# A change to a kernel

A Trainium2 kernel in Tile. Each change is traced through the code before it is run; then its result is given, and at the end why.

## The inputs

From the reference program:

~~~python
D_MODEL = 2048
BATCH = 1
SEQ = 256
DEPTH = 1
HEAD_DIM = 64
Q_BLOCK = 128
RMS_EPS = 1e-6
MASK_VALUE = -1e30
ALIBI_MAX_EXP = 8.0
FOX_HEADS = 7
NSA_HEADS = 8
NSA_KV_GROUPS = 2
NSA_CMP_LEN = 32
NSA_CMP_STRIDE = 16
NSA_SEL_BLOCK = 64
NSA_TOP_N = 16
NSA_WINDOW = 512
NSA_FORCE_SCORE = 1e4
DIL_CONFIGS = ((128, 1), (512, 4), (2048, 16))
DIL_HEADS_PER_GROUP = 3
DIL_HEADS = DIL_HEADS_PER_GROUP * len(DIL_CONFIGS)
DIFF_HEADS = 4
DIFF_QK_DIM = 64
DIFF_V_DIM = 2 * DIFF_QK_DIM
MIX_WIDTH = (FOX_HEADS + NSA_HEADS + DIL_HEADS) * HEAD_DIM + DIFF_HEADS * DIFF_V_DIM
D_FF = ((8 * D_MODEL + 3 * 256 - 1) // (3 * 256)) * 256
NSA_KV = NSA_KV_GROUPS * HEAD_DIM
N_IN = sum(w for _, w in IN_SPLITS)
CHUNK = 64
N_MEM = 256
NORM_EPS = 1e-6
NEG_INF = -1e30
A_HEADS = 8
A_HEAD_DIM = 128
A_WIDTH = A_HEADS * A_HEAD_DIM
A_LEFT_CHUNKS = 8
A_BAND = (A_LEFT_CHUNKS + 1) * CHUNK
REL_CLIP = 128
B_HEADS = 16
B_HEAD_DIM = 64
B_WIDTH = B_HEADS * B_HEAD_DIM
DECAY_LORA = 64
def setup_inputs(seed=0):
    out = dict(first_inputs(seed))
    for name, value in second_inputs(seed + 1).items():
        if name != "x":
            out[name + "_2"] = value
    return out
def setup_inputs(seed=0):
    import zlib
    import numpy as np
    out = dict(_drawn_inputs(seed))
    spreads = {}
    factors = {'norm_mix_g': 8.0,
     'norm_ffn_g': 7.757,
     'fox_f_bias': 3.138,
     'nsa_cmp_pos': 6.67,
     'diff_lambda': 3.861,
     'diff_subln_g': 8.0,
     'a_q_g_2': 8.0,
     'a_k_g_2': 8.0,
     'b_mu_w_2': 64.0,
     'b_k_k_2': 64.0,
     'b_k_a_2': 11.862,
     'b_ln_b_2': 22.434,
     'mem_norm_g_2': 8.0,
     'c_q_g_2': 8.0,
     'c_k_g_2': 8.0,
     'a_rel_bias_2': 8.0,
     'b_w2_2': 5.679,
     'b_ln_w_2': 4.788}
    for name, (base, spread) in spreads.items():
        noise = np.random.default_rng([zlib.crc32(name.encode()), seed]).standard_normal(out[name].shape)
        drawn = base * np.exp(spread * noise) if base else spread * noise
        out[name] = jnp.asarray(drawn.astype(out[name].dtype))
    for name, factor in factors.items():
        out[name] = (out[name] * factor).astype(out[name].dtype)
    return out
~~~

## The kernel

This version passes the check below. Parts that the changes do not touch are left out, as marked.

~~~python
import heapq
from collections import deque
from contextlib import ExitStack
import numpy as np
import concourse.bass as bass
import concourse.tile as tile
from concourse import mybir
from concourse._compat import with_exitstack
F32 = mybir.dt.float32
F32R = mybir.dt.float32r
AF = mybir.ActivationFunctionType
OP = mybir.AluOpType
AX = mybir.AxisListType
PSUM = bass.MemoryType.PSUM
D = 2048
S = 256
NT = D // 128
N_IN = 5919
D_FF = 5632
N2 = 16512
NEG = -1e30
EM05 = float(np.exp(-0.5))
FOX_Q, FOX_K, FOX_V = 0, 448, 896
NSA_Q, CMP_K, CMP_V, SLC_K, SLC_V, WIN_K, WIN_V = 1351, 1863, 1991, 2119, 2247, 2375, 2503
DIL_Q, DIL_K, DIL_V = 2655, 3231, 3807
DIF_Q, DIF_K, DIF_V = 4383, 4895, 5407
def shape_constants():
    p = np.arange(128)[:, None]
    c = np.arange(256)[None, :]
    dist = (128 + p - c).astype(np.float32)
    causal = dist >= 0
    def table(slope, ok):
        return np.where(ok, -np.float32(slope) * dist, np.float32(NEG)).astype(np.float32)
    def slopes(n):
        return (2.0 ** (-8.0 * np.arange(1, n + 1) / n)).astype(np.float32)
    tabs = [table(0.0, causal)]
    tabs += [table(s, causal) for s in slopes(8)]
    for h, s in enumerate(slopes(9)):
        win, dil = ((128, 1), (512, 4), (2048, 16))[h // 3]
        tabs.append(table(s, causal & (dist % dil == 0) & (dist <= win)))
    tabs += [table(s, causal) for s in slopes(4)]
    tabs = np.stack(tabs)
    i = np.arange(128)
    s64, c64 = i % 64, i // 64
    cons = {}
    cons["ident"] = np.eye(128)
    cons["ones"] = np.ones((128, 128))
    cons["bones"] = (c64[:, None] == c64[None, :])
    cons["anti"] = np.eye(128)[::-1]
    same = c64[:, None] == c64[None, :]
    incl = same & (s64[:, None] <= s64[None, :])
    excl = same & (s64[:, None] < s64[None, :])
    cons["tri2"] = -EM05 * np.concatenate([incl, excl], 1)
    cons["trif"] = (i[:, None] <= i[None, :])
    t64 = np.arange(64)
    cons["gmask"] = np.concatenate([s64[:, None] < t64[None, :], s64[:, None] <= t64[None, :]], 1)
    lm = []
    for b in (16, 32):
        lm.append((s64[:, None] // (2 * b) == t64[None, :] // (2 * b))
                  & (s64[:, None] // b % 2 == 0) & (t64[None, :] // b % 2 == 1))
    cons["lmask"] = np.concatenate(lm, 1)
    cons["qeye"] = np.tile(np.eye(16).reshape(1, 256), (128, 1))
    cons["amask"] = np.where((c <= 191) | (p >= 64), 0.0, NEG)
    sel = np.zeros((128, 7, 128))
    for h in range(7):
        sel[h, h] = 1.0
    cons["sel7"] = sel.reshape(128, 896)
    cons["vmask"] = (i[:, None] // 16 == np.arange(8)[None, :])
    ctab = np.full((128, 2, 8, 16), NEG)
    cm = np.zeros((128, 2, 16))
    for qt in range(2):
        tq = qt * 128 + np.arange(128)
        dc = (tq[:, None] - (np.arange(15) * 16 + 31)[None, :]).astype(np.float32)
        for h, s in enumerate(slopes(8)):
            ctab[:, qt, h, :15] = np.where(dc >= 0, -s * dc, NEG)
        cm[:, qt, :15] = dc >= 0
    cons["ctab"] = ctab.reshape(128, 256)
    cons["cmask"] = cm.reshape(128, 32)
    out, off = [], {}
    for phase in PHASES:
        cols, parts = 0, []
        for k in phase:
            v = np.asarray(cons[k], np.float32)
            off[k] = (cols, v.shape[1])
            cols += v.shape[1]
            parts.append(v)
        out.append(np.ascontiguousarray(np.concatenate(parts, 1), np.float32))
    return tabs, out, off
PHASES = (("ident", "ones", "bones", "anti"),
          ("trif", "vmask", "ctab", "cmask"),
          ("sel7",),
          ("tri2", "gmask", "lmask"),
          ("qeye", "amask"))
TABS, CONST, COFF = shape_constants()
BUFS = {"q": 14,  "dt": 6, "e": 8, "pt": 3, "tab": 3, "b2": 4, "tq": 1}
WB = {"W": 3, "Wh": 3, "Wl": 3}
WINDOW = 1000
AT = {"fox": 4, "nsa": 4, "dil": 4, "diff": 4, "pre": 4, "solve": 20, "a": 4, "c": 0}
ADA_PE = (4, 5, 6)
ADA_START = ((0, 4), (1, 5), (2, 6), (3, 7))
ADA_FIRST = 8
ADA_RATE = 4.0
RATE_MIX = 1.4
NARROW = {"start", "mixer"}
class Build:
    def __init__(self, ctx, tc, I, out):
        self.tc, self.nc, self.I, self.out = tc, tc.nc, I, out
        P = lambda name, bufs, **k: ctx.enter_context(tc.tile_pool(name=name, bufs=bufs, **k))
        self.cp = P("const", 1)
        self.wp = P("wts", 3)
        self.sp = P("slots", 54)
        self.tp = P("temps", 4)
        self.yp = P("tiny", 32)
        self.pd = P("pdense", 4, space=PSUM)
        self.pp = P("pside", 4, space=PSUM)
        self.dp = P("dram", 1, space=bass.MemoryType.DRAM)
        self.todo, self.seq = [], 0
        self.bg, self.credit, self.rate, self.chunks = deque(), 0.0, 0.0, 0
        self.C = {}
        self.at = 0
        self.active = []
        self.open = deque()
        self.last_pe = None
    def slot(self, shape=(128, 512), dt=F32):
        return self.sp.tile(list(shape), dt, name="s", tag="s")
    def tmp(self, shape=(128, 256), tag="q"):
        return self.tp.tile(list(shape), F32, name=tag, tag=tag, bufs=BUFS[tag])
    def pin(self, ins):
        self.tc.keep_in_program_order(ins)
    def tiny(self, n, p=128):
        t = self.yp.tile([128, 32], F32, name="y", tag="y")
        return t[:p, :n]
    def ps(self, name="ps"):
        return self.pp.tile([128, 512], F32, name="ps", tag="p")
    def mm(self, out, lhsT, rhs, start=True, stop=True):
        self.last_pe = self.nc.tensor.matmul(out, lhsT, rhs, start=start, stop=stop)
    def tr(self, out, in_, p0=0):
        n = in_.shape[0]
        self.last_pe = self.nc.tensor.transpose(out, in_, self.ident[p0:p0 + n, p0:p0 + n])
    def load(self, dst, src):
        self.pin(self.nc.sync.dma_start(dst, src))
    def rsqrt(self, out, x, t):
        v = self.nc.vector
        self.nc.scalar.activation(out, x, AF.Abs_reciprocal_sqrt)
        v.scalar_tensor_tensor(t, out, -0.5, out, op0=OP.mult, op1=OP.mult)
        v.tensor_tensor(t, t, x, op=OP.mult)
        v.scalar_tensor_tensor(out, t, 1.5, out, op0=OP.add, op1=OP.mult)
    def split(self, out, src):
        self.nc.scalar.copy(out[:, :256], src)
        self.nc.vector.tensor_tensor(out[:, 256:], src, out[:, :256], op=OP.subtract)
    def total(self, ps):
        if self.narrow:
            return ps[:, :256]
        t = self.tmp(tag="dt")
        self.nc.scalar.copy(t, ps[:, 256:512])
        self.nc.vector.tensor_tensor(t, ps[:, :256], t, op=OP.add)
        return t
    def comb(self, ps, out, scale=1.0):
        nc = self.nc
        if self.narrow:
            nc.scalar.activation(out, ps[:, :256], AF.Copy, scale=scale)
        elif scale == 1.0:
            t = self.tmp(tag="dt")
            nc.scalar.copy(t, ps[:, 256:512])
            nc.vector.tensor_tensor(out, ps[:, :256], t, op=OP.add)
        else:
            t = self.tmp(tag="dt")
            nc.scalar.activation(t, ps[:, 256:512], AF.Copy, scale=scale)
            nc.vector.scalar_tensor_tensor(out, ps[:, :256], scale, t, op0=OP.mult, op1=OP.add)
    def later(self, n, fn):
        self.seq += 1
        heapq.heappush(self.todo, (self.at + n, self.seq, fn))
    def begin(self, fn):
        self.active.append(fn())
        self.advance(self.active[-1])
    def advance(self, task):
        self.last_pe = None
        if next(task, self) is self:
            self.active.remove(task)
        if self.last_pe is not None:
            self.open.append((self.at, self.last_pe.ins.name))
    def step(self):
        self.at += 1
        for task in list(self.active):
            self.advance(task)
        while self.todo and self.todo[0][0] <= self.at:
            self.begin(heapq.heappop(self.todo)[2])
    def drain(self):
        while self.todo or self.active:
            self.step()
    def wait(self, ready):
        while not ready():
            yield
    def trickle(self, rate):
        self.credit += rate
        while self.credit >= 1 and self.bg:
            self.credit -= 1
            self.bg.popleft()()
        if not self.bg:
            self.credit = 0
    def settle(self, n):
        while self.chunks < n:
            self.bg.popleft()()
    def fence(self):
        ins = self.last_pe.ins
        while self.open and self.open[0][0] <= self.at - WINDOW:
            _, name = self.open.popleft()
            self.tc.add_manual_dep(
                ins, name, mybir.DependencyInfo(mybir.DependencyClass.NoSync, mybir.DependencyReason.DATA),
                reason="window")
    def piece(self, segs, k0, nk, ncols):
        nc = self.nc
        W = self.wp.tile([128, 1024], F32, name="W", bufs=WB["W"])
        Wh = self.wp.tile([128, 1024], F32R, name="Wh", bufs=WB["Wh"])
        Wl = self.wp.tile([128, 1024], F32R, name="Wl", bufs=WB["Wl"])
        Wv = W[:, :nk * ncols].rearrange("p (k c) -> p k c", k=nk)
        for c0, w, fn in segs:
            src = fn(k0, nk)
            nc.sync.dma_start(Wv[:, :, c0:c0 + w], src)
        n = nk * ncols
        nc.scalar.copy(Wh[:, :n], W[:, :n])
        nc.vector.tensor_tensor(Wl[:, :n], W[:, :n], Wh[:, :n], op=OP.subtract)
        r = lambda t: t[:, :n].rearrange("p (k c) -> p k c", k=nk)
        return r(Wh), r(Wl)
    def unit_b(self, X, segs, evacs):
        nb = len(evacs)
        K = len(X)
        ps = [self.pd.tile([128, 512], F32, name="pd", tag="pd") for _ in range(nb)]
        kp = 1024 // (128 * nb)
        for k0 in range(0, K, kp):
            nk = min(kp, K - k0)
            Wh, Wl = self.piece(segs, k0, nk, 128 * nb)
            for b in range(nb):
                for j in range(nk):
                    k = k0 + j
                    c = slice(b * 128, b * 128 + 128)
                    if self.narrow:
                        self.mm(ps[b][:, :256], Wh[:, j, c], X[k][:, :256], k == 0, False)
                        if k == 0 and b == 0:
                            self.fence()
                        self.mm(ps[b][:, :256], Wh[:, j, c], X[k][:, 256:], False, False)
                    else:
                        self.mm(ps[b], Wh[:, j, c], X[k], k == 0, False)
                        if k == 0 and b == 0:
                            self.fence()
                    self.mm(ps[b][:, :256], Wl[:, j, c], X[k][:, :256], False, k == K - 1)
            if k0 + nk == K:
                for b in range(nb):
                    evacs[b](ps[b])
            self.trickle(self.rate)
            self.step()
    def unit_a(self, X, segs, n, evac):
        K = len(X)
        ps = [self.pd.tile([128, 512], F32, name="pd", tag="pd") for _ in range(2)]
        kp = 1024 // n
        for k0 in range(0, K, kp):
            nk = min(kp, K - k0)
            Wh, Wl = self.piece(segs, k0, nk, n)
            for j in range(nk):
                k = k0 + j
                for t in range(2):
                    hi = X[k][:, t * 128:t * 128 + 128]
                    lo = X[k][:, 256 + t * 128:384 + t * 128]
                    self.mm(ps[t][:, :n], hi, Wh[:, j, :], k == 0, False)
                    if k == 0 and t == 0:
                        self.fence()
                    self.mm(ps[t][:, :n], hi, Wl[:, j, :], False, False)
                    self.mm(ps[t][:, :n], lo, Wh[:, j, :], False, k == K - 1)
            if k0 + nk == K:
                for t in range(2):
                    evac(t, ps[t][:, :n])
            self.trickle(self.rate)
            self.step()
    @staticmethod
    def cols(w, c, n, row0=0):
        return lambda k0, nk: w[row0 + k0 * 128:row0 + (k0 + nk) * 128, c:c + n].rearrange("(k p) c -> p k c", p=128)
    def setup(self):
        nc, I = self.nc, self.I
        con = self.cp.tile([128, CONST[0].shape[1]], F32, name="con")
        nc.sync.dma_start(con, I["const0"])
        self.C.update({k: con[:, o:o + n] for k, (o, n) in COFF.items() if k in PHASES[0]})
        self.ident = self.C["ident"]
        self.ones = self.C["ones"]
    def consts(self, n):
        w = CONST[n].shape[1]
        for a in range(0, w, 512):
            t = self.slot()
            b = min(a + 512, w)
            self.load(t[:, :b - a], self.I[f"const{n}"][:, a:b])
            for k in PHASES[n]:
                o, c = COFF[k]
                if a <= o < b:
                    self.C[k] = t[:, o - a:o - a + c]
    def columns(self, name, rows):
        nc = self.nc
        st = self.tmp((128, 128))
        r0 = 0
        for ap, r in rows:
            self.load(st[r0:r0 + r, :], ap)
            r0 += r
        p = self.ps()
        self.tr(p[:, :r0], st[:r0, :])
        t = self.cp.tile([128, r0], F32, name=name)
        nc.vector.tensor_copy(t, p[:, :r0])
        return t
    def ada_setup(self):
        nc = self.nc
        c = self.par[:, 0:16]
        t = self.tiny(16)
        nc.scalar.activation(t, c, AF.Tanh, scale=0.5)
        nc.vector.scalar_tensor_tensor(t, t, 1.0, c, op0=OP.add, op1=OP.mult)
        self.cact = self.cp.tile([128, 16], F32, name="cact")
        nc.vector.tensor_scalar(self.cact, t, 0.5, None, op0=OP.mult)
        self.mod = self.cp.tile([128, 96], F32, name="mod")
    def ada_queue(self, chunks, pe=()):
        for group in chunks:
            st = {n: {} for n in group}
            for k in range(16):
                for n in group:
                    self.bg.append(lambda n=n, k=k, st=st: (self.ada_row if n in pe else self.ada_piece)(n, k, st[n]))
    def ada_load(self, n, k):
        W = self.ada_tile()
        self.nc.sync.dma_start(W, self.I["ada_w"][0][k * 128:k * 128 + 128, n * 512:n * 512 + 512])
        return W
    def ada_done(self, n, p):
        self.nc.vector.tensor_tensor(self.mod[:, 4 * n:4 * n + 4], p, self.adab[:, 4 * n:4 * n + 4], op=OP.add)
        self.chunks += 1
    def ada_piece(self, n, k, st):
        nc = self.nc
        if k == 0:
            st["acc"] = self.acc[:, (n + n // 4) % 4]
        acc = st["acc"]
        W = self.ada_load(n, k)
        if k == 0:
            nc.vector.tensor_scalar(acc, W, self.cact[:, 0:1], None, op0=OP.mult)
        else:
            nc.vector.scalar_tensor_tensor(acc, W, self.cact[:, k:k + 1], acc, op0=OP.mult, op1=OP.add)
        if k == 15:
            p = self.ps()
            for j in range(4):
                self.mm(p[:, j:j + 1], acc[:, j * 128:(j + 1) * 128], self.ones[:, 0:1])
            self.ada_done(n, p[:, :4])
    def ada_row(self, n, k, st):
        if k == 0:
            st["p"] = self.ps()
        self.mm(st["p"][:1], self.cact[:, k:k + 1], self.ada_load(n, k), k == 0, k == 15)
        if k == 15:
            t = self.tmp((1, 512), tag="b2")
            self.nc.scalar.copy(t, st["p"][:1])
            p = self.ps()
            for j in range(4):
                self.mm(p[:, j:j + 1], t[:, j * 128:j * 128 + 128], self.ones[0:1, 0:1])
            self.ada_done(n, p[:, :4])
    def load_tok(self, src):
        nc = self.nc
        xs = [[None] * 4 for _ in range(2)]
        for q in range(4):
            for t in range(2):
                xs[t][q] = self.slot()
                self.load(xs[t][q], src[t * 128:(t + 1) * 128, q * 512:(q + 1) * 512])
        return xs
    def tok_rstd(self, xs):
        nc = self.nc
        r = self.tiny(2)
        a = self.tiny(8)
        for t in range(2):
            for q in range(4):
                j = self.tmp((128, 512), tag="b2")
                nc.scalar.activation(j, xs[t][q], AF.Square, accum_out=a[:, t * 4 + q:t * 4 + q + 1])
        x = self.tiny(2)
# ... lines 371 to 374 left out
    def spread(self, r):
        d = self.tmp()
        for t in range(2):
            self.nc.vector.tensor_scalar(d[:, t * 128:t * 128 + 128], self.ident, r[:, t:t + 1], None, op0=OP.mult)
        p = self.ps()[:, :256]
        self.mm(p, self.ones, d)
        o = self.slot()[:, :256]
        self.nc.vector.tensor_copy(o, p)
        return o
    def tok_transpose(self, xs, k):
        p = self.ps()
        for t in range(2):
            self.tr(p[:, t * 128:t * 128 + 128], xs[t][k // 4][:, (k % 4) * 128:(k % 4) * 128 + 128])
        return p[:, :256]
    def start(self):
        self.narrow = "start" in NARROW
        nc, I = self.nc, self.I
# ... lines 392 to 397 left out
        par = self.par
        self.acc = self.tmp((128, 4, 512), tag="tq")
        self.ada_queue(ADA_START, ADA_PE)
        self.ada_tile = self.slot
        mem = self.load_tok(I["mem_2"][0])
        self.trickle(ADA_FIRST)
        X = []
        for k in range(NT):
            p = self.tok_transpose(mem, k)
            t = self.tmp()
            nc.scalar.activation(t, p, AF.Identity, scale=par[:, 80 + k:81 + k])
            x = self.slot(dt=F32R)
            self.split(x, t)
            X.append(x)
# ... lines 412 to 435 left out
        self.ka1 = self.cp.tile([128, 8], F32, name="ka1")
        v.tensor_scalar(self.ka1, o["ka"], -1.0, 1.0, op0=OP.mult, op1=OP.add)
        self.mk_d = self.dp.tile([8, 128, 256], F32, name="mk_d")
        self.mv_d = self.dp.tile([2, 128, 1024], F32, name="mv_d")
# ... lines 440 to 461 left out
        def mv_evac(n):
            def f(t, ps):
                y = self.slot()
                nc.scalar.activation(y, ps, AF.Copy, scale=rm[:, t:t + 1])
                nc.gpsimd.dma_start(self.mv_d[t][:, n * 512:(n + 1) * 512], y)
            return f
# ... lines 468 to 480 left out
        A = self.tiny(16)
        self.X = []
        for q in range(4):
# ... lines 484 to 486 left out
            for k in range(4 * q, 4 * q + 4):
                t = self.tmp()
                nc.vector.tensor_tensor(t, self.h[k], rx, op=OP.mult)
                nc.scalar.activation(t, t, AF.Identity, scale=A[:, k:k + 1], bias=self.mod[:, k:k + 1])
                x = self.slot(dt=F32R)
                self.split(x, t)
                self.X.append(x)
        self.ada_tile = lambda: self.tmp((128, 512), tag="b2")
        self.ada_queue([(n,) for n in range(8, 24)])
        self.rate = RATE_MIX
    def scores(self, q, k, tab, fox=None):
        nc = self.nc
        p = self.ps()
        last = fox is None
        self.mm(p[:, 0:256], q[:, 128:256], k, True, last)
        if not last:
            self.mm(p[:, 0:256], fox[0], fox[1], False, True)
        self.mm(p[:, 256:384], q[:, 0:128], k[:, 0:128], True, last)
        if not last:
            self.mm(p[:, 256:384], fox[0], fox[1][:, 0:128], False, True)
        e = self.tmp((128, 384), tag="e")
        m = self.tiny(2)
        nm = self.tiny(2)
        sm = self.tiny(2)
        for a, (lo, hi, t0) in enumerate(((0, 256, 0), (256, 384, 128))):
            nc.vector.tensor_tensor_reduce(e[:, lo:hi], p[:, lo:hi], tab[:, t0:256], scale=1.0, scalar=-3e38,
                                           op0=OP.add, op1=OP.max, accum_out=m[:, a:a + 1])
        nc.vector.tensor_scalar(nm, m, -1.0, None, op0=OP.mult)
# ... lines 515 to 518 left out
    def weigh(self, e, f):
        for a, (lo, hi) in enumerate(((0, 256), (256, 384))):
            self.nc.scalar.activation(e[:, lo:hi], e[:, lo:hi], AF.Copy, scale=f[:, a:a + 1])
    def pt(self, e):
        p = self.ps()
        self.tr(p[:, 0:128], e[:, 256:384])
        self.tr(p[:, 128:256], e[:, 0:128])
        self.tr(p[:, 256:384], e[:, 128:256])
        t = self.tmp((128, 384), tag="pt")
        self.nc.scalar.copy(t, p[:, :384])
        return t
    def pv(self, o, v0, v1, t, start=True, stop=True):
        self.mm(o, v0, t[:, 0:256], start, False)
        self.mm(o[:, 128:256], v1, t[:, 256:384], False, stop)
    def table(self, n):
        t = self.tmp((128, 256), tag="tab")
        self.load(t, self.I["tabs"][n])
        return t
    def put(self, n, ps):
        t, h = n // 2, (n % 2) * 64
        if self.O[t] is None:
            self.O[t] = self.slot(dt=F32R)
        o = self.O[t][h:h + 64]
        self.nc.scalar.copy(o[:, :256], ps)
        self.nc.vector.tensor_tensor(o[:, 256:], ps, o[:, :256], op=OP.subtract)
    def recip(self, s):
        r = self.tiny(s.shape[1])
        self.nc.vector.reciprocal(r, s)
        return r
    def fox_head(self, h):
        q, k = self.hq[h], self.hk[h]
        tab = self.table(0)
        yield from self.wait(lambda: self.ncum is not None)
        e, m, sm = self.scores(q, k, tab, (self.sel7[h], self.ncum))
        self.weigh(e, self.recip(sm))
        yield
        t = self.pt(e)
        yield
        hf = (h % 2) * 64
# ... lines 558 to 595 left out
    def nsa_gates(self):
        nc = self.nc
        g = self.cp.tile([128, 48], F32, name="gates")
        for t in range(2):
            nc.scalar.activation(g[:, 24 * t:24 * t + 24], self.nv[t][:, 256:280], AF.Tanh, scale=0.5)
        nc.vector.tensor_scalar(g, g, 0.5, 0.5, op0=OP.mult, op1=OP.add)
        self.gate = g.rearrange("p (t h b) -> p t h b", t=2, b=3)
    def nsa_compress(self):
        nc, v, I = self.nc, self.nc.vector, self.I
# ... lines 605 to 607 left out
        for kv in range(2):
            w1 = self.wp.tile([128, 1024], F32, name="W", bufs=WB["W"])
# ... lines 610 to 689 left out
    def nsa_head(self, h):
# ... lines 691 to 694 left out
        n = 7 + h
        tab = self.table(1 + h)
        es = []
        yield
        for br, k in ((1, self.nks), (2, self.nkw)):
            e, m, sm = self.scores(q, k[hf:hf + 64], tab)
            f = self.recip(sm)
            for a in range(2):
# ... lines 703 to 705 left out
            yield
        ts = [self.pt(e) for e in es]
        yield from self.wait(lambda: self.pct is not None)
        yield
        of = (n % 2) * 64
# ... lines 711 to 716 left out
    def dil_triple(self, i):
        nc, v = self.nc, self.nc.vector
        M = self.tiny(6)
        Z = self.tiny(6)
        es = []
        for g in range(3):
            h = 3 * g + i
            tab = self.table(9 + h)
            yield
            e, m, sm = self.scores(self.dq[h], self.dk[h], tab)
            v.tensor_copy(M[:, 2 * g:2 * g + 2], m)
            v.tensor_copy(Z[:, 2 * g:2 * g + 2], sm)
# ... lines 729 to 744 left out
        for g in range(3):
            h = 3 * g + i
            n = 15 + h
            t = self.pt(es[g])
            yield
            of = (n % 2) * 64
# ... lines 751 to 755 left out
    def diff_lam(self):
# ... lines 757 to 766 left out
        self.nlam = self.cp.tile([128, 1], F32, name="nlam")
        v.tensor_tensor(self.nlam, s[:, 1:2], s[:, 0:1], op=OP.subtract)
        v.tensor_scalar(self.nlam, self.nlam, -0.2, None, op0=OP.add)
    def diff_head(self, h):
        nc, v = self.nc, self.nc.vector
        tab = self.table(18 + h)
        es, fs = [], []
        yield
        for m in range(2):
            e, _, sm = self.scores(self.fq[h][64 * m:64 * m + 64], self.fk[h][64 * m:64 * m + 64], tab)
            es.append(e)
            fs.append(self.recip(sm))
# ... lines 779 to 783 left out
        yield
        t = self.pt(es[0])
        yield
        p = self.ps()[:, :256]
# ... lines 788 to 799 left out
        v.scalar_tensor_tensor(y, y, self.V["subln"], r, op0=OP.mult, op1=OP.mult)
        self.O[12 + h] = self.slot(dt=F32R)
        self.split(self.O[12 + h], y)
    def mixer(self):
        self.narrow = "mixer" in NARROW
        I, X = self.I, self.X
# ... lines 806 to 812 left out
        self.O = [None] * 16
        slots = {}
        def dest(kind, scale):
            s = slots.get(kind)
            if s is None or s[1] == 2:
                s = slots[kind] = [self.slot(), 0]
            d = s[0][:, s[1] * 256:s[1] * 256 + 256]
            s[1] += 1
            return d, (lambda ps: self.comb(ps, d, scale))
        def block(segs, kind, scale=1.0):
            d, ev = dest(kind, scale)
            o, out = 0, []
            for c, n in segs:
                out.append((o, n, cols(w, c, n)))
                o += n
            return d, ev, out
        def pair(b0, b1, contiguous=None):
            if contiguous is not None:
                segs = [(0, 256, cols(w, contiguous, 256))]
            else:
                segs = b0[2] + [(128 + o, n, f) for o, n, f in b1[2]]
            self.unit_b(X, segs, [b0[1], b1[1]])
            return b0[0], b1[0]
# ... lines 836 to 846 left out
        def keep(dst, n):
            def f(t, ps):
                dst[t] = self.slot()
                self.nc.scalar.copy(dst[t][:, :n], ps)
            return f
# ... lines 852 to 854 left out
        for h in range(7):
            self.later(AT["fox"] * h, lambda h=h: self.fox_head(h))
        ck, cv = pair(block([(CMP_K, 128)], "ck"), block([(CMP_V, 128)], "ck"), CMP_K)
        self.ncmp = [ck, cv]
# ... lines 859 to 868 left out
        for h in range(8):
            self.later(8 + AT["nsa"] * h, lambda h=h: self.nsa_head(h))
        dq, dk = [], []
        for j in (0, 2):
# ... lines 873 to 881 left out
        for i in range(3):
            self.later(4 + AT["dil"] * i, lambda i=i: self.dil_triple(i))
        self.fq, self.fk = [], []
        for j in (0, 2):
# ... lines 886 to 892 left out
        for h in range(4):
            self.later(AT["diff"] * h, lambda h=h: self.diff_head(h))
        w = I["w_out"][0]
        g1 = self.mod[:, 32:48]
# ... lines 897 to 907 left out
        def ev(ps):
            h = self.h[f]
            nc.vector.scalar_tensor_tensor(h, self.total(ps), g[:, f:f + 1], h, op0=OP.mult, op1=OP.add)
            if ss is not None:
                q = self.tmp()
                nc.scalar.activation(q, h, AF.Square)
                self.mm(ss[0][:, :256], self.ones, q, f == 0, f == 15)
                if gain is not None:
                    q = self.tmp()
                    nc.scalar.activation(q, h, AF.Square, scale=gain[:, f:f + 1])
                    self.mm(ss[1][:, :256], self.ones, q, f == 0, f == 15)
        return ev
    def ffn(self):
        self.narrow = "ffn" in NARROW
        nc, I = self.nc, self.I
# ... lines 923 to 926 left out
        A = self.tiny(16)
        nc.vector.scalar_tensor_tensor(A, self.mod[:, 64:80], 1.0, self.par[:, 32:48], op0=OP.add, op1=OP.mult)
        X = []
        for k in range(NT):
            t = self.tmp()
            nc.vector.tensor_tensor(t, self.h[k], r, op=OP.mult)
            nc.scalar.activation(t, t, AF.Identity, scale=A[:, k:k + 1], bias=self.mod[:, 48 + k:49 + k])
            xk = self.slot(dt=F32R)
            self.split(xk, t)
            X.append(xk)
# ... lines 937 to 940 left out
        for hh in range(2):
            G = []
            for n in range(0, 22, 2):
                c = (hh * 22 + n) * 128
                gs = [self.tmp(), self.tmp()]
                def gate(b):
                    def f(ps):
                        nc.scalar.activation(gs[b], self.total(ps), AF.Silu)
                    return f
                def up(b):
                    def f(ps):
                        t = self.tmp()
                        nc.vector.tensor_tensor(t, self.total(ps), gs[b], op=OP.mult)
                        x = self.slot(dt=F32R)
                        self.split(x, t)
                        G.append(x)
                    return f
# ... lines 958 to 966 left out
    def final_norm(self):
# ... lines 968 to 983 left out
        X = []
        for k in range(NT):
            t = self.tmp()
            nc.scalar.activation(t, self.h[k], AF.Identity, scale=gg[:, k:k + 1])
            xk = self.slot(dt=F32R)
            self.split(xk, t)
            X.append(xk)
        self.X = X
        p = self.ps()
        self.rcol = self.cp.tile([128, 2], F32, name="rcol")
# ... lines 994 to 996 left out
        self.xd = self.dp.tile([2, 128, 2048], F32, name="xd")
        def x2_part(q):
# ... lines 999 to 1005 left out
            for tt in range(2):
                p = self.ps()
                for j in range(4):
                    self.tr(p[:, j * 128:(j + 1) * 128], ts[j][:, tt * 128:tt * 128 + 128])
                x = self.tmp((128, 512), tag="b2")
                nc.scalar.copy(x, p)
                nc.gpsimd.dma_start(self.xd[tt][:, q * 512:(q + 1) * 512], x)
        for q in range(4):
            self.later(4 + 4 * q, lambda q=q: x2_part(q))
    def comb_r(self, ps, out, scale=1.0):
        x = self.total(ps)
        if scale == 1.0:
            self.nc.vector.tensor_tensor(out, x, self.rt, op=OP.mult)
        else:
            self.nc.vector.scalar_tensor_tensor(out, x, scale, self.rt, op0=OP.mult, op1=OP.mult)
    def silu_half(self, z):
        t = self.tmp()
        self.nc.scalar.activation(t, z, AF.Tanh)
        self.nc.vector.scalar_tensor_tensor(z, t, 1.0, z, op0=OP.add, op1=OP.mult)
    def rw_lora(self):
        nc, v, I = self.nc, self.nc.vector, self.I
        w = I["w_in_2"][0]
        wa = self.slot()
        def ev(ps):
            self.pin(v.memset(wa[:, 0:1], 0.0))
            self.comb_r(ps, wa[:, 1:257])
# ... lines 1032 to 1061 left out
    def rw_lerp(self, raw, i, which):
        v = self.nc.vector
        d = self.tmp()
        v.tensor_tensor(d, raw[:, 0:256], raw[:, 1:257], op=OP.subtract)
        o = self.tmp() if which < 2 else self.rw[i]["vb"][:, :256]
        v.scalar_tensor_tensor(o, d, self.V["mu"][:, which * 8 + i:which * 8 + i + 1], raw[:, 1:257],
                               op0=OP.mult, op1=OP.add)
        return o
    def rw_pre(self, i, raw):
        nc, v = self.nc, self.nc.vector
        V = self.V
# ... lines 1073 to 1078 left out
        for tt in range(2):
            self.mm(p3[:, :, tt * 128:tt * 128 + 128],
                    self.sig[tt][i // 4][:, (i % 4) * 128:(i % 4) * 128 + 128],
                    self.C["tri2"].rearrange("p (x t) -> p x t", x=2))
        dec = self.tmp((128, 512), tag="b2")
        Pt, Pe = dec[:, :256], dec[:, 256:]
        nc.scalar.activation(dec, p, AF.Exp)
# ... lines 1086 to 1104 left out
        ar = st["ar"] = self.slot((128, 4, 2, 64))
        bk = self.tmp((128, 4, 2, 64), tag="b2")
        c4 = lambda t: t.rearrange("p (c t) -> p c t", c=4)
        v.scalar_tensor_tensor(ar[:, :, 0, :], c4(kn), -1.0, c4(Pe), op0=OP.mult, op1=OP.mult)
# ... lines 1109 to 1139 left out
    def rw_solve(self, g):
        nc, v = self.nc, self.nc.vector
        B = self.tmp((128, 16, 16))
# ... lines 1143 to 1147 left out
        Q = self.tmp((128, 16, 16))
# ... lines 1149 to 1154 left out
        T = self.tmp((128, 16, 16))
        v.tensor_copy(T, Q.rearrange("p a b -> p b a"))
        nc.gpsimd.dma_start(self.qd[g, 0], T)
        nc.gpsimd.dma_start(self.qd[g, 1], Q)
        tq = self.tmp((128, 4, 4, 2, 64), tag="tq")
        self.pin(v.memset(tq, 0.0))
        for h in range(2):
            for b in range(4):
                s = slice(h * 64 + b * 16, h * 64 + b * 16 + 16)
                for x in range(2):
                    dst = tq[s, :, :, x, b * 16:b * 16 + 16].rearrange("p j c t -> p (j c) t")
                    nc.gpsimd.dma_start(dst, self.qd[g, x][s].rearrange("q s t -> s q t"))
        for j in range(4):
            self.rw[4 * g + j]["tq"] = tq[:, j]
    def rw_merge(self, i):
        nc, v = self.nc, self.nc.vector
        st = self.rw[i]
        t = st["tq"]
        ro = self.tmp((128, 2, 4, 64), tag="b2")
        for h in range(2):
            s = slice(64 * h, 64 * h + 64)
# ... lines 1176 to 1201 left out
    def rw_scan(self, g, c):
        nc, v = self.nc, self.nc.vector
        R = [self.rw[4 * g + j] for j in range(4)]
# ... lines 1205 to 1209 left out
        ST, O = self.rwst, self.rwo
        cs = slice(c * 64, c * 64 + 64)
        uv = self.tmp((128, 4, 2, 64), tag="b2")
        p = self.ps().rearrange("p (j h t) -> p j h t", j=4, h=2)
        for j in range(4):
            self.mm(p[64:128, j, 0, :], R[j]["vb"][0:64, cs], self.ident[0:64, 0:64])
            self.tr(p[0:64, j, 1, :], R[j]["vb"][64:128, cs], 64)
        nc.scalar.copy(uv[64:128, :, 0, :], p[64:128, :, 0, :])
# ... lines 1218 to 1236 left out
        for j in range(4):
            for h in range(2):
                s = hs[h]
                self.mm(pu[s, j, :], R[j]["tq"][s, c, 1, :], wt[s, j, :])
        nc.scalar.copy(uv[0:64, :, 0, :], pu[0:64])
        v.tensor_copy(uv[64:128, :, 1, :], pu[64:128])
# ... lines 1243 to 1289 left out
    def rwkv(self):
        nc, I = self.nc, self.I
# ... lines 1292 to 1294 left out
        self.rd = self.dp.tile([2, 2, 4, 4, 64, 64], F32, name="rd")
        self.qd = self.dp.tile([2, 2, 128, 16, 16], F32, name="qd")
# ... lines 1297 to 1300 left out
        def raw_evac(i, which):
            def f(ps):
                s = self.tmp((128, 257), tag="e")
                self.pin(nc.vector.memset(s[:, 0:1], 0.0))
                self.comb_r(ps, s[:, 1:257])
                raws[i, which] = s
            return f
        def group(g):
            for i in range(4 * g, 4 * g + 4, 2):
                for which in range(3):
                    self.unit_b(self.X, [(0, 256, cols(w, 4096 + which * 1024 + i * 128, 256))],
                                [raw_evac(i, which), raw_evac(i + 1, which)])
                for a in range(2):
                    self.later(AT["pre"] * a, lambda i=i + a: self.rw_pre(i, [raws.pop((i, j)) for j in range(3)]))
            self.later(AT["pre"] * 2, lambda: chain(g))
        def chain(g):
            four = range(4 * g, 4 * g + 4)
            yield from self.wait(lambda: all("bkt" in self.rw.get(i, ()) for i in four))
            self.rw_solve(g)
            for _ in range(AT["solve"]):
                yield
            run = []
# ... lines 1323 to 1333 left out
        def together(run, n):
            while len(run) >= n:
                for r in list(run):
                    if next(r, self) is self:
                        run.remove(r)
                yield
        self.rw_group = group
        def z_evac(i):
            def f(ps):
                z = self.tmp()
                self.comb_r(ps, z, 0.5)
                self.silu_half(z)
                st = self.rw[i]
                nc.vector.tensor_tensor(z, z, st["y"], op=OP.mult)
                self.yb[i] = self.slot(dt=F32R)
                self.split(self.yb[i], z)
            return f
        self.bz = lambda i: self.unit_b(self.X, [(0, 256, cols(w, 7168 + i * 128, 256))],
                                        [z_evac(i), z_evac(i + 1)])
    def a_bias(self):
# ... lines 1354 to 1367 left out
        self.fd = self.dp.tile([8, 384], F32, name="fd")
# ... lines 1369 to 1390 left out
    def a_head(self, h, q, k):
        nc, v = self.nc, self.nc.vector
        yield from self.qk_norm([[q], [k]], [[self.V["aqg"]], [self.V["akg"]]], 128)
        tr = self.tmp(tag="tab")
        self.load(tr, bass.AP(tensor=self.fd.tensor, offset=self.fd.offset + h * 384,
                                        ap=[[1, 128], [1, 256]]))
        p = self.ps()
# ... lines 1398 to 1411 left out
        yield
        t = self.pt(e)
        yield
        p = self.ps()[:, :256]
# ... lines 1416 to 1419 left out
    def c_head(self, h, q):
# ... lines 1421 to 1443 left out
        for mt in range(2):
            for t in range(2):
                self.tr(p[:, mt, t * 128:t * 128 + 128], e[:, t, mt * 128:mt * 128 + 128])
        pt = self.slot((128, 2, 256))
        nc.scalar.copy(pt, p)
        yield
        p = self.ps().rearrange("p (a q) -> p a q", a=2)
        for a in range(2):
            for mt in range(2):
                self.mm(p[:, a], mv[:, mt, a * 128:a * 128 + 128], pt[:, mt], mt == 0, mt == 1)
        for a in range(2):
            v.tensor_copy(q[a], p[:, a])
            self.yco[2 * h + a] = q[a]
    def second(self):
        self.narrow = "second" in NARROW
        nc, v, I = self.nc, self.nc.vector, self.I
# ... lines 1460 to 1468 left out
        def av_evac(n):
            def f(t, ps):
                self.av[n][t] = self.slot()
                v.tensor_scalar(self.av[n][t], ps, self.rcol[:, t:t + 1], None, op0=OP.mult)
            return f
# ... lines 1474 to 1476 left out
        for h in range(0, 8, 2):
# ... lines 1478 to 1481 left out
            for a in range(2):
                c = slice(a * 256, a * 256 + 256)
                self.later(AT["a"] * a, lambda h=h + a, s=s, c=c: self.a_head(h, s[0][:, c], s[1][:, c]))
        self.rw_group(1)
        self.yco = [None] * 8
        for h in range(4):
            s = self.slot()
            ev = [lambda ps, a=a, s=s: self.comb_r(ps, s[:, a * 256:a * 256 + 256]) for a in range(2)]
            self.unit_b(self.X, [(0, 256, cols(w, 8320 + h * 256, 256))], ev)
            self.later(AT["c"], lambda h=h, s=s: self.c_head(h, [s[:, :256], s[:, 256:]]))
        self.ya, self.yc = [None] * 8, [None] * 8
        def z_evac(src, dst, i):
            def f(ps):
                z = self.tmp()
                self.comb_r(ps, z, 0.5)
                self.silu_half(z)
                v.tensor_tensor(z, z, src[i], op=OP.mult)
                dst[i] = self.slot(dt=F32R)
                self.split(dst[i], z)
            return f
# ... lines 1502 to 1510 left out
        M = []
        ups = ((10368, self.ya, I["w_up_a_2"][0]), (12416, self.yb, I["w_up_b_2"][0]),
               (14464, self.yc, I["w_up_c_2"][0]))
        for n in range(0, 16, 2):
# ... lines 1515 to 1517 left out
                def gate(b):
                    def f(ps):
                        self.comb_r(ps, gs[b])
                        nc.scalar.activation(gs[b], gs[b], AF.Tanh, scale=0.5)
                    return f
                def up(b):
                    def f(ps):
                        t = self.tmp()
                        self.comb(ps, t, 0.5)
                        mm = m[:, b * 256:b * 256 + 256]
                        if x == 0:
                            v.scalar_tensor_tensor(mm, gs[b], 1.0, t, op0=OP.add, op1=OP.mult)
                        else:
                            v.scalar_tensor_tensor(t, gs[b], 1.0, t, op0=OP.add, op1=OP.mult)
                            v.tensor_tensor(mm, mm, t, op=OP.add)
                    return f
                self.unit_b(self.X, [(0, 256, cols(w, base + n * 128, 256))], [gate(0), gate(1)])
                self.unit_b(y, [(0, 256, cols(wu, n * 128, 256))], [up(0), up(1)])
            for b in range(2):
                mt = self.slot(dt=F32R)
                self.split(mt, m[:, b * 256:b * 256 + 256])
                M.append(mt)
        def out_evac(q):
            def f(t, ps):
                x = xs[t][q]
                v.tensor_tensor(x, ps, x, op=OP.add)
                nc.sync.dma_start(self.out[0][t * 128:t * 128 + 128, q * 512:(q + 1) * 512], x)
            return f
# ... lines 1546 to 1552 left out
def tile_hybrid_two_blocks(ctx, tc, ins, out):
    b = Build(ctx, tc, ins, out)
    b.start()
    b.mixer()
    b.ffn()
    b.second()
_OUTS = [((1, 256, 2048), "float32")]
def kernel(**inputs):
# ... lines 1561 to 1566 left out
    for name, a in list(inputs.items()) + [(f"const{n}", c) for n, c in enumerate(CONST)] + [("tabs", TABS)]:
        a = np.ascontiguousarray(a)
        arrays[f"in_{name}_dram"] = a
        aps[name] = nc.dram_tensor(f"in_{name}_dram", a.shape, _mybir.dt.from_np(a.dtype), kind="ExternalInput").ap()
    outs = []
    for i, (shape, dtype) in enumerate(_OUTS):
        dt = _mybir.dt.from_np(np.dtype(dtype))
        outs.append(nc.dram_tensor(f"out_{i}_dram", shape, dt, kind="ExternalOutput").ap())
    with _tile.TileContext(nc) as tc:
# ... lines 1576 to 1580 left out
~~~

## The check

Each version is built for the chip and then run in the instruction-level simulator with its race detector on. The run must end, and the outputs must be finite and agree with the reference within bounds. A version can fail by a data race, a semaphore race, a deadlock, NaN or inf, wrong values, a read of memory that it has not written, or a refusal by the build. The simulator fills memory that was never written with NaN and refuses most reads of bytes that still belong to an earlier tile. Tile gives a tile its slot at its first write; tiles of one tag take their slots in the order in which the code first writes them, while other ready work may be reordered; a deadlock over slots is found when the kernel is built.

## Change 1, to the kernel above

~~~diff
--- before.py
+++ after.py
@@ -92,13 +92,13 @@
           ("tri2", "gmask", "lmask"),
           ("qeye", "amask"))
 TABS, CONST, COFF = shape_constants()
-BUFS = {"q": 14,  "dt": 6, "e": 8, "pt": 3, "tab": 3, "b2": 4, "tq": 1}
-WB = {"W": 3, "Wh": 3, "Wl": 3}
+BUFS = {"q": 16, "e": 8, "pt": 3, "tab": 3, "b2": 4, "tq": 1}
+WB = {"W": 5, "Wh": 4, "Wl": 3}
 WINDOW = 1000
-AT = {"fox": 4, "nsa": 4, "dil": 4, "diff": 4, "pre": 4, "solve": 20, "a": 4, "c": 0}
+AT = {"fox": 4, "nsa": 4, "dil": 4, "diff": 4, "pre": 4, "solve": 20, "a": 4, "c": 2}
 ADA_PE = (4, 5, 6)
 ADA_START = ((0, 4), (1, 5), (2, 6), (3, 7))
-ADA_FIRST = 8
+ADA_FIRST = 12
 ADA_RATE = 4.0
 RATE_MIX = 1.4
 NARROW = {"start", "mixer"}
@@ -108,7 +108,7 @@
         P = lambda name, bufs, **k: ctx.enter_context(tc.tile_pool(name=name, bufs=bufs, **k))
         self.cp = P("const", 1)
         self.wp = P("wts", 3)
-        self.sp = P("slots", 54)
+        self.sp = P("slots", 50)
         self.tp = P("temps", 4)
         self.yp = P("tiny", 32)
         self.pd = P("pdense", 4, space=PSUM)
@@ -151,7 +151,7 @@
     def total(self, ps):
         if self.narrow:
             return ps[:, :256]
-        t = self.tmp(tag="dt")
+        t = self.tmp()
         self.nc.scalar.copy(t, ps[:, 256:512])
         self.nc.vector.tensor_tensor(t, ps[:, :256], t, op=OP.add)
         return t
@@ -160,11 +160,11 @@
         if self.narrow:
             nc.scalar.activation(out, ps[:, :256], AF.Copy, scale=scale)
         elif scale == 1.0:
-            t = self.tmp(tag="dt")
+            t = self.tmp()
             nc.scalar.copy(t, ps[:, 256:512])
             nc.vector.tensor_tensor(out, ps[:, :256], t, op=OP.add)
         else:
-            t = self.tmp(tag="dt")
+            t = self.tmp()
             nc.scalar.activation(t, ps[:, 256:512], AF.Copy, scale=scale)
             nc.vector.scalar_tensor_tensor(out, ps[:, :256], scale, t, op0=OP.mult, op1=OP.add)
     def later(self, n, fn):
~~~

### Trace

1. The hunks in order.
 - `BUFS`: "q" goes from 14 to 16 and "dt" (6) disappears. Tiles of tag q are [128, 256] F32 by default, 1 KiB per partition.
 - `WB`: "W" goes from 3 to 5, "Wh" from 3 to 4, and "Wl" stays at 3. Each is [128, 1024] at 4 bytes, 4 KiB per partition.
 - `AT["c"]`: 0 to 2. It touches only the start step of `c_head`.
 - `ADA_FIRST`: 8 to 12. It touches the first `trickle` in `start`.
 - `P("slots", 54)` becomes 50.
 - `total` and both wide branches of `comb`: the scratch tile moves from tag dt to tag q.

2. Space. The q buffers grow by 2 KiB and dt gives back 6 KiB. The W tags go from 9 to 12 tiles, 36 to 48 KiB, which adds 12 KiB. The slots shrink from 108 to 100 KiB, which gives back 8 KiB. The sum is +2 - 6 + 12 - 8 = 0 bytes per partition. PSUM pools are unchanged. Space closes with the same total as before.

3. Is any use of "dt" left, which would make `BUFS[tag]` fail? `tmp` indexes `BUFS[tag]`. The printed uses of `tag="dt"` are the three in `total` and `comb`, and all three are rewritten to `self.tmp()`, whose default is tag q. The scratch shape (128, 256) was the default already. The operands stay the same: a ScalarE copy out of PSUM into SBUF, then a VectorE op with one PSUM and one SBUF input. The Trainium skill's PSUM page allows at most one PSUM tensor input on VectorE, and `ps[:, :256]` is the only one here. This closes.

4. Can tag q run out now that the scratch shares it? In `total`, t is written by `nc.scalar.copy(t, ps[:, 256:512])`, rewritten by the add, and read by the one instruction after the call. In `comb` it is dead after two instructions. In `up` of `ffn`, `t` is named first, but its first write is the multiply after `total`, so two q tiles coexist briefly besides `gs`. In code order at most one scratch tile is alive at a time, so a peak that fitted 14 rises to at most 15, below 16, so far as interleaving is unchanged. No certain exhaustion follows.

5. `ADA_FIRST` = 12. `ada_queue(ADA_START, ADA_PE)` queues 4 groups × 16 × 2 = 128 closures. `trickle(12)` pops 12: k = 0..5 of chunks 0 and 4. Chunk 0 uses `ada_piece`, and chunk 4 uses `ada_row` with one held bank from `pside`. With 8 they were k = 0..3, with the same one bank held. The weights come from `self.slot`, each read once by its own instruction, so four more short-lived tiles pass through. `self.acc` is indexed (n + n // 4) % 4 as before. This closes.

6. `AT["c"]` = 2. `later` pushes at `self.at + n`, and `step` starts the function when the key is at most `self.at`. With 0, the head starts on the first step after the push; with 2, on the second. A `unit_b` of 16 blocks with two evacs has kp = 1024 // 256 = 4, so four steps, and the head begins one step later. Its input `s` was written by the evacs of the unit before the push. `qk_norm` and part of `c_head` are left out; the shift alone shows no fault.

7. W buffers: `piece` writes W, Wh and Wl and every tile is read in the same unit. More buffers of W and Wh only allow more prefetch. The W tile of `nsa_compress` uses the same `WB["W"]`, so its tag has one count. This closes.

8. Slots: does any phase hold more than 50 tiles in code order? The end of `second` is printed well enough to count.
 - `self.X`: `final_norm` makes `xk = self.slot(dt=F32R)` for 16 values of k, so 16 slots.
 - `self.ya` and `self.yc`: `[None] * 8` each, filled by `dst[i] = self.slot(dt=F32R)`, so 16 slots.
 - `self.yb`: `self.yb[i] = self.slot(dt=F32R)`; `bz` handles i and i + 1, and `w_up_b_2` contracts B_WIDTH = 1024 = 8 × 128 rows, so 8 slots.
 - `M`: two `mt = self.slot(dt=F32R)` per trip of `for n in range(0, 16, 2)`.

9. Do X and the y lists stay live through the loop? Each trip runs `self.unit_b(self.X, ... base + n * 128 ...)`, which reads X[0..15], and `self.unit_b(y, ... n * 128 ...)`, which reads all 8 tiles of y, with `ups` naming ya, yb and yc. The trip n = 14 therefore still reads all 16 + 24 = 40 tiles. None can be released before it.

10. Run the loop. After n = 0: 40 + 2 = 42. After n = 2: 44. After n = 4: 46. After n = 6: 48. After n = 8: 50, so the pool is full. At n = 10, M[10] would be slot 51. After n = 12 the need is 40 + 14 = 54, which is exactly the old pool size. At n = 14 the last readers of X and y precede the last two writes of M, so 54 is enough there.

11. Could something free a slot for M[10]? M[0..9] wait for the output projection: `M` is created before the loop and collects 16 tiles for it. The call itself is left out, but `out_evac` is defined after the loop and uses the result. X and y wait for the units of n = 12 and 14. Could those run ahead of M[10]? Their evacuations feed M[12] onward, and M[10] is written earlier in the same tag, so it needs its slot first. Even with the remaining gate and up matmuls run early, every M is first written in order. X would be released only if units n = 12 and 14 advanced past M[10]; their PSUM tiles come from the 4 buffers of `pd` and each unit takes two, while six units per trip, twelve in two trips, must all be evacuated. Those evacuations go through `gs` and `m`. `m` and `gs` are allocated in left-out lines, but a scheduler would have to run two whole trips ahead of the stalled split, and any `m` taken from the slot tag would itself queue behind M[10]. The capacity argument in code order is not met.

12. Weighing: the scratch retagging, the weight buffers and the two timing constants close. The slot reduction does not: 16 X tiles, 24 y tiles and 10 M tiles fill all 50 slots, and the next M write waits for releases that come from later code. The forecast is a deadlock over tag "s", found when the kernel is built.

Verdict before the run: it deadlocks (chance of passing: 8 in 100).

### Result

The version deadlocked.

~~~text
DeadlockException: Deadlock detected!
Tile s_24177 (needed by I-24178, InstTensorCopy from kernel.py::149) is waiting for a slot of tag 's' (without tag= or offset=, a tile's tag is its name) of pool 'slots' (bufs=50); all of that tag's slots are held by s_14860, s_14878, s_14883, s_14888, s_14893, s_14898, s_14903, s_14908, s_14913, s_14918, s_14923, s_14928, s_14933, s_14938, s_14943, s_14948, s_14953, s_19881, s_19893, s_20029, s_20041, s_20143, s_20155, s_20347, s_20359, s_20549, s_20561, s_20730, s_20742, s_20926, s_20938, s_21168, s_21180, s_21401, s_21413, s_21515, s_21527, s_21629, s_21641, s_21743, s_21755, s_22237, s_222 [cut]
Tile q_24988 (needed by I-25087, InstTensorTensor from kernel.py::1018) is waiting for a slot of tag 'q' (without tag= or offset=, a tile's tag is its name) of pool 'temps' (bufs=16); all of that tag's slots are held by q_24184, q_24185, q_24332, q_24337, q_24490, q_24496, q_24650, q_24656, q_24669, q_24670, q_24817, q_24822, q_24975, q_24981, q_24987, q_25084.
Tile pd_25256 (needed by I-25264, InstMatmult from kernel.py::136) is waiting for a slot of tag 'pd' (without tag= or offset=, a tile's tag is its name) of pool 'pdense' (bufs=4); all of that tag's slots are held by pd_25089, pd_25090, pd_25156, pd_25157.
Tile Wh_25361 (needed by I-25364, InstTensorCopy from kernel.py::221) is waiting for a slot of tag 'Wh' (without tag= or offset=, a tile's tag is its name) of pool 'wts' (bufs=4); all of that tag's slots are held by Wh_25259, Wh_25281, Wh_25317, Wh_25339.
Tile Wl_25340 (needed by I-25343, InstTensorTensor from kernel.py::222) is waiting for a slot of tag 'Wl' (without tag= or offset=, a tile's tag is its name) of pool 'wts' (bufs=3); all of that tag's slots are held by Wl_25260, Wl_25282, Wl_25318.
[cut]
~~~

## Trying a fix

Steps 8 to 11 found it: `P("slots", 50)`. `s_24177` waits in `split`; the cut holder list starts with 17 old tiles, one beyond X, so exhaustion comes before step 10's M[10]. Repair: 54 slots, paid for in `WB`, because M, X and y overlap necessarily.

~~~diff
--- before.py
+++ after.py
@@ -94,5 +94,5 @@
 TABS, CONST, COFF = shape_constants()
 BUFS = {"q": 16, "e": 8, "pt": 3, "tab": 3, "b2": 4, "tq": 1}
-WB = {"W": 5, "Wh": 4, "Wl": 3}
+WB = {"W": 4, "Wh": 3, "Wl": 3}
 WINDOW = 1000
 AT = {"fox": 4, "nsa": 4, "dil": 4, "diff": 4, "pre": 4, "solve": 20, "a": 4, "c": 2}
@@ -109,5 +109,5 @@
         self.cp = P("const", 1)
         self.wp = P("wts", 3)
-        self.sp = P("slots", 50)
+        self.sp = P("slots", 54)
         self.tp = P("temps", 4)
         self.yp = P("tiny", 32)
~~~

The four slots return 8 KiB of demand; one W and one Wh less pay for it, so the total stays that of the passing kernel. The old count already carried this loop. The risk is tag q: scratch now shares its 16 tiles, against 14 plus 6 before, and a late M write may need the n = 14 units to run ahead and release ya. That takes only a few q tiles, so a pass is likely. Chance of passing: 90 in 100.

The patched version passed the check.

The run confirms that 54 slots, with one W and one Wh buffer fewer, remove the deadlock in this check; the patched version was not run on a chip. It cures the fault. It gives up the smaller slot pool, half of the added W buffers and the added Wh buffer. "W" 3 with "Wh" 4 would cost the same space. The pass proves neither hunk alone.

## Why change 1 failed

The deciding rule comes from the message: a tile waits until a holder of its tag is released. X and y are read until the n = 14 trip. At 54 slots M[12] is likely the first to wait, counting a slot for `m`, whose allocation is left out. The n = 14 trip can then release ya by its up matmuls, before any evacuation has to write `m`; at 50 the stall likely came at M[8], and the evacuations of n = 10 and 12, waiting for `m`, filled the 16 q tiles before the up matmuls of n = 14 could release ya.

On a chip. The build stops while the instructions are being ordered, so no program exists and nothing reaches a chip.

The trace in hindsight. Steps 8 to 10 decided it: X, y and M fill the slots while X and y are still read. Step 8 missed `s_14860`, likely `self.rt`, which every gate reads in `comb_r`; the line that makes it is left out.

Step 10, "After n = 8: 50, so the pool is full": with that tile the need is already 51, the counts 42 to 48 before it are each one short too, and by the spacing of the ids the stall likely comes at M[8]. "At n = 10, M[10] would be slot 51" is false likewise. "After n = 12 the need is 40 + 14 = 54": it is 55, before any `m`, so "54 is enough there" holds only because the n = 14 trip can run ahead of M[12]; the patched version passes with that count.

Step 11, "twelve in two trips, must all be evacuated", asks too much: the first up matmuls of n = 14 are the last to read ya, so a slot comes free before that unit is evacuated. From M[8] that takes the trips n = 10 and 12 and the matmuls of the first two units of n = 14. Its remark on `m` rested on a left-out line, yet names the likely mechanism. Step 12 repeats the miscount: "10 M tiles fill all 50 slots" should likely be eight M tiles beside the 41 and one more, likely `m`.

Step 4, "rises to at most 15, below 16", was tied to unchanged interleaving: the message shows 16 q tiles held and `q_24988` waiting. That is a consequence of the slot stall, since the patched version passes with the same 16.

To carry over. When a tag shared by long-lived tiles loses slots, add up every tile of it alive at each peak, here the last loop that still reads the old ones. Where the sum exceeds the slots, ask whether the readers that would release a slot can run ahead of the first stalled write with the buffers that the other tags have.
